# A change to a kernel

A Trainium2 kernel in Tile. Each change is traced through the code before it is run; then its result is given, and at the end why.

## The inputs

From the reference program:

~~~python
D_MODEL = 1024
BATCH = 1
SEQ = 1024
DEPTH = 1
GRID_W = 64
CTX_LEN = 256
CHUNK = 128
Q_BLOCK = 128
EPS = 1e-6
ROPE_THETA = 10000.0
N_MOD = 6
A_HEADS = 4
A_HEAD_DIM = 64
A_WIDTH = A_HEADS * A_HEAD_DIM
ATT_Q_HEADS = 8
ATT_KV_HEADS = 2
ATT_HEAD_DIM = 64
ATT_REP = ATT_Q_HEADS // ATT_KV_HEADS
ATT_WIDTH = ATT_Q_HEADS * ATT_HEAD_DIM
ATT_KV_WIDTH = ATT_KV_HEADS * ATT_HEAD_DIM
ATT_SCALE = ATT_HEAD_DIM ** -0.5
ROPE_AXIS_DIM = ATT_HEAD_DIM // 2
ROPE_AXIS_FREQS = ROPE_AXIS_DIM // 2
C_WIDTH = 256
D_MIX = A_WIDTH + ATT_WIDTH + C_WIDTH
D_FF = 2816
OFF_AU = 0
OFF_AV = OFF_AU + A_WIDTH
OFF_Q = OFF_AV + A_WIDTH
OFF_K = OFF_Q + ATT_WIDTH
OFF_V = OFF_K + ATT_KV_WIDTH
OFF_CB = OFF_V + ATT_KV_WIDTH
OFF_CC = OFF_CB + C_WIDTH
OFF_CH = OFF_CC + C_WIDTH
D_IN = OFF_CH + C_WIDTH
kernel_name = "hybrid_parallel_heads_diffusion_trunk"
_first_inputs = setup_inputs
~~~

The reference program's inputs, by name, type and shape:

~~~text
x: float32 [1, 1024, 1024]
c: float32 [1, 1024]
ctx: float32 [1, 256, 1024]
c_ctx: float32 [1024]
w_mod: float32 [1, 1024, 6144]
b_mod: float32 [1, 6144]
norm1_g: float32 [1, 1024]
w_in: float32 [1, 1024, 2048]
q_norm_g: float32 [1, 64]
k_norm_g: float32 [1, 64]
gmlp_w: float32 [1, 4, 128, 128]
gmlp_b: float32 [1, 4, 128]
conv_c_w: float32 [1, 3, 256]
w_out: float32 [1, 1024, 1024]
norm2_g: float32 [1, 1024]
ffn_up: float32 [1, 1024, 5632]
ffn_conv_w: float32 [1, 3, 5632]
ffn_down: float32 [1, 2816, 1024]
final_g: float32 [1024]
~~~

## The kernel

This version passes the check below. Parts that the changes do not touch are left out, as marked.

~~~python
from contextlib import ExitStack
import concourse.bass as bass
import concourse.tile as tile
from concourse import mybir
from concourse.masks import make_identity
from concourse._compat import with_exitstack
F32 = mybir.dt.float32
F32R = mybir.dt.float32r
AF = mybir.ActivationFunctionType
ALU = mybir.AluOpType
AX = mybir.AxisListType
PSUM = bass.MemoryType.PSUM
P = 128
# ... lines 14 to 25 stand in the diff
QD = 1
NQ = 1
PST = 3
GB0 = 10.3
AC0 = 11.3
WO0 = (11.5, 13, 15, 15.1)
X0 = ("c0 a0 b0 p0 e0 z0 a1 b1 p1 e1 z1", "c1 a2 b2 p2 e2 z2 a3 b3 p3 e3 z3", "")
# ... lines 33 to 49 left out
GF = (0, 1)
# ... lines 51 to 55 left out
MLAG = 8
# ... lines 57 to 67 left out
):
# ... lines 69 to 82 left out
    V, S = Engine("V", nc.vector), Engine("S", nc.scalar)
    G, T = Engine("G", nc.gpsimd), Engine("T", nc.tensor)
    def dma(o, i):
        return tc.keep_in_program_order(nc.sync.dma_start(o, i))
# ... lines 87 to 90 left out
    def pool(name, side=None):
        return tc.tile_pool(name=name, bufs=1, side=side, reuse_waits="tile")
    psb = {}
    def b1(name, n=512):
        pl, tag, bufs = psb["b1"]
        return pl.tile([P, n], F32, name=name, tag=tag, bufs=bufs)
    def b2(name):
        return psb["b2"].tile([P, 1024], F32, name=name, tag="b2", bufs=2)
    psp_ctx = ExitStack()
# ... lines 100 to 110 stand in the diff
    mhalf = const.tile([P, 16], F32, name="mhalf")
    G.memset(mhalf, -0.5)
    def rstd_gen(ss, n, width, pl, name, eng=V):
        v = pl.tile([P, width], F32, name=f"v_{name}", tag="rs_v", bufs=4)
        y = pl.tile([P, width], F32, name=f"y_{name}", tag="rs_y", bufs=4)
        t = pl.tile([P, width], F32, name=f"t_{name}", tag="rs_t", bufs=4)
# ... lines 117 to 134 left out
    at = 16
    small = []
    for nm, ap, n in (
        ("bm", b_mod, 48), ("n1", norm1_g, 8),
        ("n2", norm2_g, 8), ("cw", conv_c_w, 6), ("gb", gmlp_b, 4),
    ):
# ... lines 141 to 151 left out
    scT = const.tile([P, 8, 2], F32, name="scT")
# ... lines 153 to 160 left out
    modB = const.tile([P, KB, 2], F32, name="modB")
    mod2 = const.tile([P, 3, KB], F32, name="mod2")
    A2 = const.tile([P, KB], F32, name="A2")
    ones = const.tile([P, 2], F32, name="ones")
    V.memset(ones, 1.0)
    PASS = ((0, 0), (0, 1), (1, 0))
    def split3(hi, lo, src):
# ... lines 168 to 173 stand in the diff
    def vecs2():
        pv = b1("pv2")
        T.transpose(pv[:, 0:NV - 16], vr[0:NV - 16, :], ident[0:NV - 16, 0:NV - 16])
        V.tensor_copy(vT[:, 16:NV], pv[:, 0:NV - 16])
        bm = rows["bm"]
        V.tensor_scalar(bm1, vT[:, bm + 8:bm + 16], 1.0, None, ALU.add)
    sel = const.tile([4, 2], F32, name="sel")
    V.tensor_tensor(sel, ident[0:4, 0:2], ident[0:4, 2:4], ALU.add)
    def mod_tail(j, half, acc):
        for q in range(4):
            w_ = raw(f"w2_{j}{half}{q}").rearrange("p (k n) -> p k n", k=2)
            c0 = (2 + j) * D + half * 512
            dma(w_, w_mod[q * 256:(q + 1) * 256, c0:c0 + 512]
                .rearrange("(k p) n -> p k n", p=P))
            for kk in range(2):
                k = 2 * q + kk
                if k == 0:
                    G.tensor_scalar(acc, w_[:, kk, :], scT[:, k, 0:1], 1.0,
                                    ALU.mult, ALU.mult)
                else:
                    V.scalar_tensor_tensor(acc, w_[:, kk, :], scT[:, k, 0:1], acc,
# ... lines 195 to 209 stand in the diff
                         start=True, stop=True)
            b0 = rows["bm"] + 16 + 8 * j + 4 * half
            V.tensor_tensor(mod2[:, j, 4 * half:4 * half + 4],
                            pm_[:, 0:8].rearrange("p (q t) -> p q t", t=2)[:, :, 0],
                            vT[:, b0:b0 + 4], ALU.add)
        mlast.append(last)
    mlast = []
    def mod_run(js, acc, lag):
        n, at = 0, []
        for j in js:
            for half in range(2):
                for _ in mod_tail(j, half, acc(f"mac{j}{half}")):
                    n += 1
                    yield
                    if at and n >= at[0] + lag:
                        at.pop(0)
                        mlast.pop(0)()
                at.append(n)
        while mlast:
            n += 1
            yield
            if n >= at[0] + lag:
                at.pop(0)
                mlast.pop(0)()
    def fill(n):
        for _ in range(n):
            next(mfill, None)
    tps = {}
    Qt = [[None, None], [None, None]]
    Kt = [None, None]
    def scores(tb, g):
        hf, i = tb // 4, tb % 4
        pl = []
        st = sm[(2 * tb + g) % 4]
        box = {}
# ... lines 245 to 253 left out
        def lat_mm(h, n):
            if n == 0:
                box["sl"] = tps["pst"].tile([P, NT], F32, name=f"sl{tb}{g}{h}", tag="sl", bufs=2)
            sl = box["sl"]
# ... lines 258 to 263 left out
        def top(h):
            V.tensor_reduce(v(0, h), box["sl"], axis=AX.X, op=ALU.max, negate=True)
            V.tensor_tensor(v(2, h), v(0, h), v(1, h), ALU.min)
            box["sl", h] = box["sl"]
        def soft(h):
            if h == 0:
                if (tb, g) == (0, 0):
                    box["pc"] = raw("pc00").rearrange("p (h n) -> p h n", h=4)
                else:
                    box["pc"] = tps["tp"].tile([P, 4, NC_], F32, name=f"pc{tb}{g}", tag="pc",
# ... lines 274 to 280 stand in the diff
            S.activation(box["pc"][:, h, :], box["sc"][:, h % 2, :], AF.Exp, bias=v(2, h),
                         accum_out=v(4, h))
        def norm(h):
            V.tensor_tensor(v(5, h), v(3, h), v(4, h), ALU.add)
            V.reciprocal(v(6, h), v(5, h))
            for t_ in (box["pc"][:, h, :], pl[h + 1]):
                G.tensor_scalar(t_, t_, v(6, h), 1.0, ALU.mult, ALU.mult)
        ops = {"c": ctx_mm, "a": lambda h: lat_mm(h, 0), "b": lambda h: lat_mm(h, 1),
               "p": top, "e": soft, "z": norm}
        def item(t):
            for o in t.split():
                ops[o[0]](int(o[1]))
# ... lines 293 to 302 stand in the diff
            return wk.tile([P, 2, 256], F32R, name=name, tag="ws", bufs=12)
        def w1k(name, n=256, dt=F32, tag="w1k", bufs=6):
# ... lines 305 to 311 stand in the diff
            return [t_[:, j, :] for j in range(2)]
        def norm_x(*a):
            for _ in norm_gen(*a):
                pass
        def norm_gen(tiles, at, nm, sq, sc):
            n = len(tiles)
            jnk = {e: wk.tile([P, 1024], mybir.dt.bfloat16, name=f"jnk{nm}{e}", tag="ws", bufs=12)
                   for e in sorted(set(sq))}
            for i, t_ in enumerate(tiles):
                acc = ss1[:, at + i:at + i + 1]
# ... lines 322 to 324 left out
                    V.scalar_tensor_tensor(jnk["V"], t_, 1.0, t_, ALU.mult, ALU.mult,
                                           accum_out=acc)
            yield
            rg = rstd_gen(ss1[:, at:at + n], D, n, wk, f"x{nm}")
# ... lines 329 to 331 left out
            for i, t_ in enumerate(tiles):
                if sc[i] == "S":
                    S.activation(t_, t_, AF.Copy, scale=r[:, i:i + 1])
# ... lines 335 to 342 stand in the diff
        tmph = {}
        def x_tr(nm, tiles, kb):
            pt = b1(f"pt{nm}{kb}")
            for i, t_ in enumerate(tiles):
                T.transpose(pt[:, i * P:(i + 1) * P], t_[:, kb * P:(kb + 1) * P], ident)
# ... lines 348 to 354 stand in the diff
            if on_pool == "G":
                G.tensor_scalar(hi, tmp, 1.0, 1.0, ALU.mult, ALU.mult)
            elif on_pool == "V":
                V.tensor_copy(hi, tmp)
            else:
                S.copy(hi, tmp)
            sub_lo(lo, tmp, hi)
# ... lines 362 to 383 left out
        c4 = wk.tile([P, KB, 4], F32R, name="c4")
        S.copy(c4[:, :, 0:2], scT)
# ... lines 386 to 392 stand in the diff
                    .rearrange("(k p) n -> p k n", p=P))
            wraw[kb] = wt
        whl = {}
        def gsplit(kb, j):
# ... lines 397 to 403 stand in the diff
        def gemv(kb):
            if kb in GF:
                pm = b1(f"pm{kb}")
                pj = pm[0:2, 0:256].rearrange("p (j n) -> p j n", j=2)
                for k in range(KB):
                    T.matmul(pj, scT[:, k, :], wraw[kb][:, :, k, :],
                             start=k == 0, stop=k == KB - 1)
# ... lines 411 to 418 left out
        def mod_kb(kb, pm):
            n, sl = (2, ident[0:2, 0:2]) if kb in GF else (4, sel)
# ... lines 421 to 425 left out
            V.tensor_scalar(modB[:, kb, :], pm[:, 256:258], vec("bm", kb), None, ALU.add)
# ... lines 427 to 454 left out
        def kk(kb):
# ... lines 456 to 479 left out
        for t in range(2, KB + 2):
# ... lines 481 to 496 left out
            if t == WKV:
                w_kv, wrest = w_group(1024, w_raw)
                for k in range(t - 1):
                    kk(k)
            if t > WKV:
                if t == WKV + 1:
                    wrest()
                kk(t - 2)
# ... lines 505 to 511 stand in the diff
        dma(gqk[:, 1, :], k_norm_g.partition_broadcast(P))
        V.tensor_scalar(gqk[:, 0, :], gqk[:, 0, :], 0.125, None, ALU.mult)
# ... lines 514 to 520 stand in the diff
                                gqk[:, i, :].unsqueeze(1).broadcast_to([P, 8, 64]), ALU.mult)
                for a in range(2):
# ... lines 523 to 525 left out
                    G.tensor_tensor(hv(rt[:, i, 1]), hv(csn[:, 1]),
                                    gs.unsqueeze(1).broadcast_to([P, 8, 2, 16]), ALU.mult)
# ... lines 528 to 569 left out
        def kv_post(pre, nm, tb, kdst):
# ... lines 571 to 576 left out
            def tail():
                pk = b1(f"pk{nm}")
                for g in range(2):
                    T.transpose(pk[:, g * P:(g + 1) * P], kd[:, g * P:(g + 1) * P], ident)
# ... lines 581 to 583 left out
            pend.append(tail)
        def k_lat(tb):
# ... lines 586 to 604 stand in the diff
            if kb < KB:
                px = x_tr("b", xt[1], kb)
                h_evac("b", px, 512, kb, 0, hsl(1, kb, 0), hsl(1, kb, 1), HI1[kb])
            elif kb - KB < CX:
                c_x(kb - KB)
# ... lines 610 to 615 left out
        for kb in range(CX, 2):
            c_x(kb)
        kv_post(*chains.pop(0))
        for tb in range(4, 8):
# ... lines 620 to 623 left out
        for kb in range(2, KB + 2):
# ... lines 625 to 634 left out
        for tb in range(2):
            pre = kv_pre(pts[tb], f"c{tb}", VC[:, tb])
            chains.append((pre, f"c{tb}", None, k_ctx(tb)))
        def d_part(pt, w, j, hf, kbs):
            for kb in kbs:
                for a, b in PASS:
# ... lines 641 to 647 stand in the diff
            pts = [b1(f"p{nm}{j}{hf}") for j, hf in QUAD[:2]]
            for kbs in (range(4), range(4, KB)):
# ... lines 650 to 657 left out
        def t_run(nm, w, n):
            pts = [b1(f"p{nm}{tb}", 256) for tb in range(n)]
            for kbs in (range(4), range(4, KB)):
# ... lines 661 to 664 left out
                        yield pts[tb]
            for tb in range(n, 8):
# ... lines 667 to 673 stand in the diff
                nxt()
            S.copy(ch[:, j, hf * 512:(hf + 1) * 512], pt)
            if chains:
                kv_post(*chains.pop(0))
# ... lines 678 to 680 left out
        def q_group(g, nxt, nxt_col):
            res, mids = None, []
# ... lines 683 to 689 stand in the diff
                hg = head_rope(*pre, 4, 0, f"q{g}{tb}", tb)
                q3, rb = next(hg)
# ... lines 692 to 708 left out
                pend.append(q_tail)
                if tb == 5:
                    res = w_group(nxt_col)
            if mids:
# ... lines 713 to 719 stand in the diff
            flush(2 - i if i < 2 else 0)
            sl = ch[:, j, hf * 512:(hf + 1) * 512]
            V.tensor_tensor(sl, sl, pt, ALU.mult)
            fill(FILL)
            if hf == 1:
                z, y = ch[:, j, :], cmT[:, j, :]
                V.tensor_scalar(y, z, vec("cw", 2 + j), None, ALU.mult)
                V.scalar_tensor_tensor(y[:, 1:], z[:, :-1], vec("cw", j), y[:, 1:],
                                       ALU.mult, ALU.add)
                V.scalar_tensor_tensor(y[:, :-1], z[:, 1:], vec("cw", 4 + j), y[:, :-1],
                                       ALU.mult, ALU.add)
# ... lines 731 to 739 stand in the diff
            S.activation(vv, pt, AF.Gelu_apprx_tanh)
            v3 = vv.rearrange("p (h d) -> p h d", h=4)
            mu = wk.tile([P, 4], F32, name=f"mu{tb}", tag="ssq", bufs=6)
            V.tensor_reduce(mu, v3, axis=AX.X, op=ALU.add)
            V.tensor_scalar(mu, mu, -1.0 / 64, None, ALU.mult)
            V.tensor_tensor(v3, v3, mu.unsqueeze(2).broadcast_to([P, 4, 64]), ALU.add)
# ... lines 746 to 756 left out
        for tb, pt in enumerate(t_run("av", w_av, NAV)):
# ... lines 758 to 766 left out
        while lns:
            for g_ in list(lns):
                if next(g_, 1):
# ... lines 770 to 776 stand in the diff
                w_cb, nxt = w_group(1280)
            if tb == 7:
                nxt()
            if tb == 3:
                gwT = [ws(f"gwT{l}").rearrange("p a n -> p (a n)") for l in range(2)]
                pg = b1("pg")
# ... lines 783 to 785 left out
        for h in range(4):
            pt = b1(f"pgm{h}")
            for i, (a, b) in enumerate(PASS):
                T.matmul(pt, gwT[a][:, h * P:(h + 1) * P],
                         (vh, vl)[b][:, h].rearrange("p c d -> p (c d)"),
                         start=i == 0, stop=i == 2)
# ... lines 792 to 798 stand in the diff
                T.transpose(pt[:, i * P:(i + 1) * P], u[:, hf * 4 + i, j * P:(j + 1) * P], ident)
            S.copy(aT[:, j, hf * 512:(hf + 1) * 512], pt)
        for j, hf in QUAD:
            a_tr(j, hf)
        QUAD[1:3] = QUAD[2:0:-1]
        for i, ((j, hf), pt) in enumerate(zip(QUAD, d_run("cb", w_cb))):
            sl = cmT[:, j, hf * 512:(hf + 1) * 512]
            V.tensor_tensor(sl, sl, pt, ALU.mult)
            if i == 1:
# ... lines 808 to 810 left out
                pst = tps["pst"] = ps_ctx.enter_context(
                    tc.tile_pool(name="pst", bufs=1, space=PSUM, reuse_waits="tile"))
# ... lines 813 to 816 left out
    gbp = ctx.enter_context(tc.tile_pool(name="gbp", bufs=1, side="right", reuse_waits="tile"))
    gB = [gbp.tile([P, 1024], F32, name="gB0", tag="gB0", bufs=1), None]
    def make_gB0():
        for half in range(2):
            pb = b1(f"pgb0{half}")
# ... lines 822 to 827 left out
    def make_acm(hf, tiles):
        for i, src in ((0, aT), (2, cmT)):
            split3(tiles[0][:, i:i + 2, :], tiles[1][:, i:i + 2, :],
                   src[:, :, hf * 512:(hf + 1) * 512])
        acm[hf] = tiles
    wos = []
    def w_out_part(i):
        n2, q = i // 4, i % 4
        r = raw(f"wo{i}").rearrange("p (k n) -> p k n", k=2)
        dma(r, w_out[q * 256:(q + 1) * 256, n2 * 512:(n2 + 1) * 512]
# ... lines 838 to 852 stand in the diff
            box = {}
            def tr_step(kb):
# ... lines 855 to 863 left out
            def av_step(kb):
                if kb == AVF:
                    box["acc"] = pst.tile([P, 512], F32, name=f"acc{tb}{g}", tag="acc", bufs=1)
                acc = box["acc"]
# ... lines 868 to 871 left out
            def fin(_):
                acc = box["acc"]
# ... lines 874 to 887 left out
        for n in range(len(prog), 20 * len(prog)):
            u_, at = n // len(prog), n % len(prog)
# ... lines 890 to 902 left out
    def psum_main():
        ps_ctx.close()
        psm = ctx.enter_context(tc.tile_pool(name="psm", bufs=1, space=PSUM, reuse_waits="tile"))
        psb["b1"] = (psm, "b1", 8)
    drp = ctx.enter_context(tc.tile_pool(name="drp", bufs=1, space=bass.MemoryType.DRAM))
    xf = ctx.enter_context(pool("xf", "right"))
# ... lines 909 to 931 stand in the diff
    def mixl(kb, l, tb):
        hf, i = tb // 4, tb % 4
        if kb < 2:
            t_ = acm[hf][l][:, kb, :]
        elif kb < 6:
            t_ = att[hf][l][:, kb - 2, :]
        else:
            t_ = acm[hf][l][:, kb - 4, :]
        return t_[:, i * P:(i + 1) * P]
    def o_mm(n2, tb):
        pt = b1(f"po{n2}{tb}")
        for kb in range(KB):
            w_ = wos[4 * n2 + kb // 2]
            for a, b in PASS:
                T.matmul(pt, mixl(kb, a, tb), w_[:, b, kb % 2, :],
                         start=kb == 0 and a == b, stop=kb == KB - 1 and a == 1)
        sl = x1(tb)[:, n2 * 512:(n2 + 1) * 512]
        V.tensor_tensor(sl, sl, pt, ALU.add)
    rs2 = {}
    xs = {}
    def stats2(tb):
# ... lines 953 to 959 stand in the diff
    def h_raw(hf, kb, dst):
        pt = b1(f"p2_{hf}{kb}")
        for i in range(4):
# ... lines 963 to 971 stand in the diff
        else:
            S.copy(hi, src)
        sub_lo(lo, src, hi)
    raw0 = [None, None]
# ... lines 976 to 1012 stand in the diff
            rs.append(r)
        return rs[0][:, 0], rs[1][:, 0], rs[0][:, 1], rs[1][:, 1]
    class Pair:
        def __init__(self, n):
            self.n = n
            self.ps, self.m, self.w = {}, {}, {}
# ... lines 1019 to 1023 left out
        def split(self, k, src):
            t_ = self.w[k] = w4(f"w{k}_{self.n}", [P, 2, 4, P])
            S.copy(t_[:, 0], src)
            sub_lo(t_[:, 1], src, t_[:, 0])
        def load(self):
            if self.a is None:
                self.a = dict(zip(("A11", "A12", "A21", "A22"), up_load(self.n)))
        def prep(self):
            if self.sum:
                return
            self.load()
            a_ = self.a
            self.weights("M1", True)
            s1 = self.sum["M5"] = self.s("S1")
            G.tensor_tensor(s1, a_["A21"], a_["A22"], ALU.add)
            G.tensor_tensor(a_["A21"], a_["A11"], a_["A21"], ALU.subtract)
            G.tensor_tensor(a_["A11"], s1, a_["A11"], ALU.subtract)
            self.sum["M7"], self.sum["M6"] = a_["A21"], a_["A11"]
        def weights(self, k, first=False):
            if k in self.w:
                return
            if not first:
                self.prep()
            if k in self.w:
                return
            a_ = self.a
            if k == "M3":
                self.weights("M2")
                G.tensor_tensor(a_["A12"], a_["A12"], a_["A11"], ALU.subtract)
                self.sum[k] = a_["A12"]
            src = {"M1": "A11", "M2": "A12", "M4": "A22"}.get(k)
            self.split(k, a_[src] if src else self.sum[k])
# ... lines 1056 to 1058 left out
        def mm(self, k, steps=range(4)):
            self.weights(k)
            bk = self.BANK[k]
            if bk not in self.ps:
                self.ps[bk] = b1(f"p{bk}{self.n}")
            first = k in ("M1", "M6", "M5")
            ps, t_ = self.ps[bk], self.w[k]
            for i in steps:
                hm = Hm[self.RHS[k], i // 2]
                for a, b in PASS:
                    T.matmul(ps, t_[:, a, i, :], hm[:, i % 2, b, :],
                             start=first and i == 0 and a == b,
                             stop=i == 3 and a == 1, skip_group_check=not first)
            if 3 in steps:
# ... lines 1073 to 1079 stand in the diff
            S.copy(self.m["1"], self.ps["X"])
# ... lines 1081 to 1098 stand in the diff
            if n % 2:
# ... lines 1100 to 1106 stand in the diff
                V.scalar_tensor_tensor(y_[:, 1:], src[:, :-1], fcw[:, cb:cb + 1], y_[:, 1:],
                                       ALU.mult, ALU.add)
                V.scalar_tensor_tensor(y_[:, :-1], src[:, 1:], fcw[:, 88 + cb:89 + cb],
                                       y_[:, :-1], ALU.mult, ALU.add)
            S.activation(yg, yg, AF.Silu)
# ... lines 1112 to 1118 stand in the diff
            psum_main()
        if tb < PST:
            psb["b1"] = (pst, "sl", 2) if tb % 3 else (pst, "sc", 1)
        o_mm(0, tb)
        if tb >= OF0:
# ... lines 1124 to 1175 stand in the diff
        n, k = seq[at]
        if k == "M2" and n + 1 < NF:
# ... lines 1178 to 1183 stand in the diff
        g = t2(f"g{j}{hf}")
# ... lines 1185 to 1207 stand in the diff
    def d_mm(j, i, n2, tiles):
        if (i, n2) not in po:
            po[i, n2] = b1(f"pd{i}{n2}")
        gt, wt = tiles
        for a, b in PASS:
            T.matmul(po[i, n2], gt[:, a, i * P:(i + 1) * P], wt[:, b, n2 * 512:(n2 + 1) * 512],
# ... lines 1214 to 1224 stand in the diff
        r = rstd_from(ssf, D, 1, xf, f"fin{tb}")
        for n2 in range(2):
            cs = slice(n2 * 512, (n2 + 1) * 512)
            V.scalar_tensor_tensor(x1(tb)[:, cs], x1(tb)[:, cs], r, fg[:, cs],
                                   ALU.mult, ALU.mult)
            dma(out[tb * P:(tb + 1) * P, cs], x1(tb)[:, cs])
    ss7 = xf.tile([P, 3], F32, name="ss7")
    def final_half(n2, cs):
        sl = x1(7)[:, cs]
# ... lines 1234 to 1245 left out
    BOTH = [(i, n2) for i in range(4) for n2 in range(2)]
    last = []
    for j in range(NF):
        ts = early[j] if j < len(early) else d_load0(j)
        if j < 2 or j >= NF - 4:
            last.append(ts)
# ... lines 1252 to 1259 stand in the diff
                        d_mm(k, i, n2, last[k])
                last.clear()
        elif j < NF - 4:
            for i, n2 in BOTH:
                d_mm(j, i, n2, ts)
# ... lines 1265 to 1271 stand in the diff
        for k, ts in enumerate(last):
            d_mm(NF - 4 + k, i, n2, ts)
        evac(i, n2)
    late = []
    for j in range(NF):
        if j < NF - LATE:
# ... lines 1278 to 1284 stand in the diff
            final(j)
        if j < NF - LATE:
            for i, n2 in BOTH:
                d_mm(j, i, n2, ts)
        else:
            late.append(ts)
# ... lines 1291 to 1294 left out
        for n2 in range(2):
# ... lines 1296 to 1322 left out
def kernel(**inputs):
# ... lines 1324 to 1332 left out
    for name, a in data:
        arrays[f"in_{name}"] = a
        args.append(nc.dram_tensor(f"in_{name}", a.shape, mybir.dt.from_np(a.dtype),
                                   kind="ExternalInput").ap())
    args.append(nc.dram_tensor("out_x", (NT, D), F32, kind="ExternalOutput").ap())
# ... lines 1338 to 1341 left out
~~~

## The check

Each version is built for the chip and then run in the instruction-level simulator with its race detector on. The run must end, and the outputs must be finite and agree with the reference within bounds. A version can fail by a data race, a semaphore race, a deadlock, NaN or inf, wrong values, a read of memory that it has not written, or a refusal by the build. The simulator fills memory that was never written with NaN and refuses most reads of bytes that still belong to an earlier tile. Tile gives a tile its slot at its first write; tiles of one tag take their slots in the order in which the code first writes them, while other ready work may be reordered; a deadlock over slots is found when the kernel is built.

## Change 1, to the kernel above

~~~diff
--- before.py
+++ after.py
@@ -14,12 +14,13 @@
 D = 1024
 NT = 1024
 NC_ = 256
-NB8 = 18
 NT2 = 7
 NW4 = 7
-NWR = 3
+NWR = 6
 AHEAD = 3
 LATE = 6
+GW0 = 4
+RAMP = "M1_0 M1_1 H0 C0 H1 M1_2 C1 M2_0 S0 P2 H2 C2 S1 H3 M2_1 C3 M2_2 S2 S3"
 KB = 8
 DFF = 2816
 NF = DFF // P
@@ -100,11 +101,11 @@
     psb["b1"] = (psp_ctx.enter_context(tc.tile_pool(name="psp", bufs=1, space=PSUM)), "b1", 8)
     const = ctx.enter_context(tc.tile_pool(name="const", bufs=1))
     wrp = ctx.enter_context(tc.tile_pool(name="wrp", bufs=1))
-    big = ctx.enter_context(tc.tile_pool(name="big", bufs=1))
+    mxp = ctx.enter_context(tc.tile_pool(name="mxp", bufs=1))
     def raw(name):
         return wrp.tile([P, 1024], F32, name=name, tag="wr", bufs=NWR)
-    def b8(name, shape, dt=F32R):
-        return big.tile(shape, dt, name=name, tag="b8", bufs=NB8)
+    def mx(name, shape, dt=F32R):
+        return mxp.tile(shape, dt, name=name, tag="mx", bufs=8)
     ident = const.tile([P, P], F32, name="ident")
     make_identity(nc, ident)
     sm = [const.tile([P, 32], F32, name=f"sm{i}") for i in range(4)]
@@ -168,6 +169,8 @@
         S.copy(hi, src)
         sub_lo(lo, src, hi)
     kvq = ctx.enter_context(tc.tile_pool(name="kvq", bufs=1))
+    def kq(name, shape, dt=F32R):
+        return kvq.tile(shape, dt, name=name, tag="kq", bufs=7)
     KC = kvq.tile([P, 2, 2, NC_], F32R, name="KC", tag="kc", bufs=1)
     VC = kvq.tile([P, 2, 2, P], F32R, name="VC")
     bm1 = const.tile([P, KB], F32, name="bm1")
@@ -195,15 +198,6 @@
                                            ALU.mult, ALU.add)
             yield
         def last():
-            if j == 3:
-                pb = b1(f"pgb1{half}")
-                T.matmul(pb, ones[:, 0:1].broadcast_to([P, P]), acc, start=True, stop=True)
-                sl = t2(f"g2_{half}")
-                dma(sl, b_mod[40 + 4 * half:44 + 4 * half, :].rearrange("a n -> (a n)")
-                    .partition_broadcast(P))
-                V.tensor_tensor(sl, sl, pb, ALU.add)
-                dma(g2d[:, half * 512:(half + 1) * 512], sl)
-                return
             pm_ = b1(f"pm2_{j}{half}")
             for q in range(4):
                 T.matmul(pm_[:, 2 * q:2 * q + 2], acc[:, q * P:(q + 1) * P], ones,
@@ -274,7 +268,7 @@
                                                bufs=2)
                 pl.append(box["pc"])
             if h % 2 == 0:
-                box["pp"] = pp_tile(f"pp{tb}{g}{h}", h)
+                box["pp"] = hp.tile([P, 2, NT], F32, name=f"pp{tb}{g}{h}", tag="h0", bufs=4)
             p_ = box["pp"][:, h % 2, :]
             pl.append(p_)
             S.activation(p_, box.pop(("sl", h)), AF.Exp, bias=v(2, h), accum_out=v(3, h))
@@ -293,10 +287,6 @@
         return item, pl
     h_ctx = ExitStack()
     hp = h_ctx.enter_context(tc.tile_pool(name="hp", bufs=1))
-    def pp_tile(name, h):
-        if h:
-            return b8(name, [P, 2, NT], F32)
-        return hp.tile([P, 2, NT], F32, name=name, tag="h0", bufs=2)
     with ExitStack() as p_ctx:
         wk = p_ctx.enter_context(tc.tile_pool(name="wk", bufs=1))
         def ws(name):
@@ -305,7 +295,7 @@
             return wk.tile([P, n], dt, name=name, tag=tag, bufs=bufs)
         ss1 = wk.tile([P, 10], F32, name="ss1")
         def load_x(name, src, i):
-            t_ = b8(f"{name}{i}", [P, 2, 1024], F32)
+            t_ = kq(f"{name}{i}", [P, 2, 1024], F32)
             for j in range(2):
                 r0 = (2 * i + j) * P
                 dma(t_[:, j, :], src[r0:r0 + P, :])
@@ -335,8 +325,7 @@
                 else:
                     (V if sc[i] == "V" else G).tensor_scalar(t_, t_, r[:, i:i + 1], 1.0, ALU.mult,
                                                              ALU.mult)
-        hT = [[hp.tile([P, 4, 512], F32R, name=f"hT0_{i}", tag="h0", bufs=2) if i < 2 else
-               b8(f"hT0_{i}", [P, 4, 512]) for i in range(4)],
+        hT = [[hp.tile([P, 4, 512], F32R, name=f"hT0_{i}", tag="h0", bufs=4) for i in range(4)],
               [None] * 4]
         def hsl(half, kb, lo):
             return hT[half][2 * lo + kb // 4][:, kb % 4, :]
@@ -348,7 +337,7 @@
             return pt
         def h_evac(nm, pt, n, kb, who, hi, lo, on_pool):
             if kb % 4 == 0:
-                tmph[nm] = b8(f"tmp{nm}{kb}", [P, 4, 512], F32)
+                tmph[nm] = mx(f"tmp{nm}{kb}", [P, 4, 512], F32)
             tmp = tmph[nm][:, kb % 4, 0:n]
             S.activation(tmp, pt[:, 0:n], AF.Identity,
                          bias=modB[:, kb, who:who + 1], scale=modA[:, kb, who:who + 1])
@@ -386,7 +375,7 @@
         sub_lo(c4[:, :, 2:4], scT, c4[:, :, 0:2])
         wraw = {}
         def gemv_load(kb):
-            wt = b8(f"wm_{kb}", [P, 2, KB, P], F32)
+            wt = kq(f"wm_{kb}", [P, 2, KB, P], F32)
             for j in range(2):
                 w_ = wt[:, j]
                 dma(w_, w_mod[:, j * D + kb * P:j * D + (kb + 1) * P]
@@ -397,7 +386,7 @@
             if kb >= KB or kb in GF:
                 return
             if j == 0:
-                whl[kb] = [b8(f"wm{l}_{kb}", [P, KB, 2 * P]) for l in range(2)]
+                whl[kb] = [mx(f"wm{l}_{kb}", [P, KB, 2 * P]) for l in range(2)]
             hl = whl[kb]
             split3(hl[0][:, :, j * P:(j + 1) * P], hl[1][:, :, j * P:(j + 1) * P],
                    wraw[kb][:, j])
@@ -505,7 +494,7 @@
         order(ORD[2])
         load_b()
         xc = load_x("xc", cx, 0)
-        csg = b8("csn", [P, 2048], F32)
+        csg = mx("csn", [P, 2048], F32)
         csn = csg[:, 0:1024].rearrange("p (a b d) -> p a b d", a=2, b=8)
         gqk = csg[:, 1024:1152].rearrange("p (a d) -> p a d", a=2)
         dma(gqk[:, 0, :], q_norm_g.partition_broadcast(P))
@@ -514,7 +503,7 @@
         dma(csn[:, 0], cos_t.rearrange("(b p) d -> p b d", p=P))
         dma(csn[:, 1], sin_t.rearrange("(b p) d -> p b d", p=P))
         norm_b()
-        rt = b8("rt", [P, 2, 2, 8, 64], F32)
+        rt = mx("rt", [P, 2, 2, 8, 64], F32)
         def rope_tables():
             for i in range(2):
                 G.tensor_tensor(rt[:, i, 0], csn[:, 0],
@@ -586,19 +575,19 @@
             return lambda g: (Kt[g][:, 0, tb * P:(tb + 1) * P], Kt[g][:, 1, tb * P:(tb + 1) * P])
         def k_ctx(tb):
             return lambda g: (KC[:, g, 0, tb * P:(tb + 1) * P], KC[:, g, 1, tb * P:(tb + 1) * P])
-        Vt = b8("V", [P, 8, 2, P])
+        Vt = kq("V", [P, 8, 2, P])
         chains = []
         for tb in range(4):
             pre = kv_pre(pts[tb], f"l{tb}", Vt[:, tb])
             chains.append((pre, f"l{tb}", tb, k_lat(tb)))
         for i in range(4):
-            hT[1][i] = b8(f"hT1_{i}", [P, 4, 512])
+            hT[1][i] = mx(f"hT1_{i}", [P, 4, 512])
         pts = [b1(f"pkl{tb}", 256) for tb in range(4, 8)]
         hC = []
         def c_x(kb):
             if not hC:
-                Kt[:] = [b8(f"K{g}", [P, 2, 1024]) for g in range(2)]
-                hC.extend(b8(f"hC{i}", [P, KB, NC_]) for i in range(2))
+                Kt[:] = [kq(f"K{g}", [P, 2, 1024]) for g in range(2)]
+                hC.extend(kq(f"hC{i}", [P, KB, NC_]) for i in range(2))
             px = x_tr("c", xc, kb)
             h_evac("c", px, NC_, kb, 1, hC[0][:, kb, :], hC[1][:, kb, :], HI2[kb])
         for kb in range(KB + 2):
@@ -641,7 +630,7 @@
                     T.matmul(pt, w(kb, a)[:, j * P:(j + 1) * P], hsl(hf, kb, b),
                              start=kb == 0 and a == b, stop=kb == KB - 1 and a == 1)
         order("")
-        macc = b8("macc", [P, 4, 512], F32)
+        macc = mx("macc", [P, 4, 512], F32)
         mfill = mod_run((0,), lambda nm: macc[:, int(nm[-1]), :], 2)
         QUAD = [(j, hf) for j in range(2) for hf in range(2)]
         def d_run(nm, w):
@@ -667,7 +656,7 @@
                 pt = b1(f"p{nm}{tb}", 256)
                 tok_mm(pt, lhs_tok(tb), w)
                 yield pt
-        ch = b8("ch", [P, 2, 1024], F32)
+        ch = mx("ch", [P, 2, 1024], F32)
         w_q = [None, None]
         for i, ((j, hf), pt) in enumerate(zip(QUAD, d_run("ch", w_ch))):
             if i == 3:
@@ -683,7 +672,7 @@
             for tb, pt in enumerate(t_run(f"q{g}", w_q[g], NQ)):
                 hf, i = tb // 4, tb % 4
                 if i == 0:
-                    Qt[hf][g] = b8(f"Q{hf}{g}", [P, 4, 512])
+                    Qt[hf][g] = kq(f"Q{hf}{g}", [P, 4, 512])
                 if tb == 7:
                     res[1]()
                 pre = head_pre(pt, 4, f"q{g}{tb}")
@@ -713,7 +702,7 @@
                 mids.pop()()
             return res
         w_cc, nxt = q_group(0, nxt, 1536)
-        cmT = b8("cmT", [P, 2, 1024], F32)
+        cmT = mx("cmT", [P, 2, 1024], F32)
         for i, ((j, hf), pt) in enumerate(zip(QUAD, d_run("cc", w_cc))):
             if i == 3:
                 nxt()
@@ -731,9 +720,9 @@
             if i == 2:
                 w_q[1], nxt = w_group(768)
         w_av, nxt = q_group(1, nxt, 256)
-        vw = b8("vw", [P, 8, 256], F32)
-        vh = b8("vh", [P, 4, 8, 64])
-        vl = b8("vl", [P, 4, 8, 64])
+        vw = mx("vw", [P, 8, 256], F32)
+        vh = mx("vh", [P, 4, 8, 64])
+        vl = mx("vl", [P, 4, 8, 64])
         lns = []
         def ln(tb, pt):
             vv = vw[:, tb, :]
@@ -770,7 +759,7 @@
                     lns.remove(g_)
         gw = raw("gw").rearrange("p (k n) -> p k n", k=8)[:, 0:4, :]
         dma(gw, gmlp_w.rearrange("h p q -> p h q"))
-        u = b8("u", [P, 8, 256], F32)
+        u = mx("u", [P, 8, 256], F32)
         for tb, pt in enumerate(t_run("au", w_au, NAU)):
             S.activation(u[:, tb, :], pt, AF.Gelu_apprx_tanh)
             if tb == 5:
@@ -792,7 +781,7 @@
             uv = u[:, :, h * 64:(h + 1) * 64]
             V.scalar_tensor_tensor(uv, pt.rearrange("p (c d) -> p c d", c=8), vec("gb", h),
                                    uv, ALU.add, ALU.mult)
-        aT = b8("aT", [P, 2, 1024], F32)
+        aT = mx("aT", [P, 2, 1024], F32)
         def a_tr(j, hf):
             pt = b1(f"pa{j}{hf}")
             for i in range(4):
@@ -838,15 +827,15 @@
             .rearrange("(k p) n -> p k n", p=P))
         for kk in range(2):
             G.tensor_tensor(r[:, kk, :], r[:, kk, :], gB[0][:, n2 * 512:(n2 + 1) * 512], ALU.mult)
-        t_ = b8(f"wos{i}", [P, 2, 2, 512])
+        t_ = kq(f"wos{i}", [P, 2, 2, 512])
         split3(t_[:, 0], t_[:, 1], r)
         wos.append(t_)
     with t_ctx:
         t_ctx.push(h_ctx)
         tp = tps["tp"] = t_ctx.enter_context(pool("tp"))
-        att = [[b8(f"att{hf}{l}", [P, 4, 512]) for l in range(2)] for hf in range(2)]
+        att = [[mx(f"att{hf}{l}", [P, 4, 512]) for l in range(2)] for hf in range(2)]
         EV = [(GB0, make_gB0),
-              (AC0, lambda: make_acm(0, [b8(f"acm0{l}", [P, 4, 512]) for l in range(2)]))]
+              (AC0, lambda: make_acm(0, [mx(f"acm0{l}", [P, 4, 512]) for l in range(2)]))]
         EV += [(w, lambda: w_out_part(len(wos))) for w in WO0]
         def av(tb, g, pl):
             hf, i = tb // 4, tb % 4
@@ -909,23 +898,24 @@
     fx = ctx.enter_context(pool("fx"))
     ss2 = xf.tile([P, 8], F32, name="ss2")
     fcw = xf.tile([P, 132], F32, name="fcw")
+    def ex(name, shape, dt=F32R):
+        return fx.tile(shape, dt, name=name, tag="ex", bufs=3)
     def t2(name, shape=(P, 512), dt=F32):
         return fx.tile(list(shape), dt, name=name, tag="t2", bufs=NT2)
-    def wx(name):
-        return fx.tile([P, 1024], F32, name=name, tag="wx", bufs=3)
     def w4(name, shape, dt=F32R):
         return fx.tile(shape, dt, name=name, tag="w4", bufs=NW4)
     x1t = [None] * 4
     def x1(tb):
-        return x1t[tb // 2][:, tb % 2, :]
+        t_ = x1t[tb // 2]
+        return t_[tb % 2] if isinstance(t_, list) else t_[:, tb % 2, :]
     x1d = [drp.tile([P, 1024], F32, name=f"x1d{tb}") for tb in range(8)]
-    g2d = drp.tile([P, 1024], F32, name="g2d")
     gud = [drp.tile([P, 1024], F32, name=f"gud{j}") for j in range(NF)]
-    make_acm(1, [b8(f"acm1{l}", [P, 4, 512]) for l in range(2)])
+    make_acm(1, [ex(f"acm1{l}", [P, 4, 512]) for l in range(2)])
     def load_x1(tb):
         if tb < 8:
             if tb % 2 == 0:
-                x1t[tb // 2] = b8(f"x1_{tb}", [P, 2, 1024], F32)
+                x1t[tb // 2] = ((mx if tb else ex)(f"x1_{tb}", [P, 2, 1024], F32) if tb < 6 else
+                                [w4(f"x1_{t_}", [P, 1024], F32) for t_ in (6, 7)])
             dma(x1(tb), x[tb * P:(tb + 1) * P, :])
     load_x1(0)
     load_x1(1)
@@ -953,7 +943,6 @@
         jk = t2(f"jk{tb}", (P, 1024), mybir.dt.bfloat16)
         S.activation(jk, x1(tb), AF.Square, accum_out=ss2[:, tb:tb + 1])
         rs2[tb] = rstd_from(ss2[:, tb:tb + 1], D, 1, xf, f"n2_{tb}")
-        dma(x1d[tb], x1(tb))
     def norm2(tb, xh):
         V.tensor_scalar(xh, x1(tb), rs2[tb], None, ALU.mult)
         xs[tb] = xh
@@ -963,9 +952,11 @@
             T.transpose(pt[:, i * P:(i + 1) * P], xs[4 * hf + i][:, kb * P:(kb + 1) * P], ident)
         S.activation(dst, pt, AF.Identity, bias=mod2[:, 1, kb:kb + 1], scale=A2[:, kb:kb + 1])
     Hm = {}
+    HPOOL = {"B11": (mx, mx), "B21": (mx, mx), "B22": (mx, kq), "T1": (mx, kq), "T2": (ex, ex),
+             "T3": (mx, kq), "T4": (kq, kq)}
     def h_split(m, i, src, on):
         if i % 2 == 0:
-            Hm[m, i // 2] = b8(f"H{m}_{i}", [P, 2, 2, 512])
+            Hm[m, i // 2] = HPOOL[m][i // 2](f"H{m}_{i}", [P, 2, 2, 512])
         hi, lo = [Hm[m, i // 2][:, i % 2, l, :] for l in range(2)]
         if on == "G":
             G.tensor_scalar(hi, src, 1.0, 1.0, ALU.mult, ALU.mult)
@@ -976,37 +967,36 @@
     def h_first(kb):
         i, s_ = kb // 2, kb % 2
         if kb % 4 == 0:
-            raw0[i // 2] = b8(f"raw0_{i}", [P, 2, 2, 512], F32)
+            raw0[i // 2] = (mx if i else ex)(f"raw0_{i}", [P, 2, 2, 512], F32)
         dst = raw0[i // 2][:, i % 2, s_, :]
         h_raw(0, kb, dst)
         h_split(("B11", "B21")[s_], i, dst, "G")
     ht = {}
     def h_second(i):
         if i % 2 == 0:
-            t_ = b8(f"ht{i}", [P, 4, 512], F32)
-            ht[i] = [t_[:, q, :] for q in range(4)]
+            ht[i] = [t2(f"ht{i}{q}") for q in range(3)]
         else:
             t_ = [kvq.tile([P, 2, 512], F32, name=f"hta{i}", tag="kc", bufs=1),
                   gbp.tile([P, 2, 512], F32, name=f"htb{i}", tag="gB0", bufs=1)]
-            ht[i] = [t_[q // 2][:, q % 2, :] for q in range(4)]
+            ht[i] = [t_[q // 2][:, q % 2, :] for q in range(3)]
         for s_ in range(2):
             h_raw(1, 2 * i + s_, ht[i][s_])
     def h_comb(i):
         b11, b21 = [raw0[i // 2][:, i % 2, s_, :] for s_ in range(2)]
-        b12, (c1, c3) = ht[i][0:2], ht[i][2:4]
+        b12, c1 = ht[i][0:2], ht[i][2]
         h_split("B22", i, b12[1], "S")
         V.tensor_tensor(c1, b12[0], b11, ALU.subtract)
         h_split("T1", i, c1, "S")
         V.tensor_tensor(c1, b12[1], c1, ALU.subtract)
         h_split("T2", i, c1, "S")
-        G.tensor_tensor(c3, b12[1], b12[0], ALU.subtract)
-        h_split("T3", i, c3, "G")
+        G.tensor_tensor(b12[0], b12[1], b12[0], ALU.subtract)
+        h_split("T3", i, b12[0], "G")
         G.tensor_tensor(c1, b21, c1, ALU.subtract)
         h_split("T4", i, c1, "S")
     def up_load(n):
         rs = []
         for s_ in range(2):
-            r = (raw(f"wu{n}_0") if s_ == 0 else wx(f"wu{n}_1")).rearrange("p (c i n) -> p c i n", c=2, n=P)
+            r = raw(f"wu{n}_{s_}").rearrange("p (c i n) -> p c i n", c=2, n=P)
             for c_, cb in enumerate((n, NF + n)):
                 dma(r[:, c_], ffn_up[:, cb * P:(cb + 1) * P]
                     .rearrange("(i s p) n -> s p i n", p=P, s=2)[s_])
@@ -1073,7 +1063,7 @@
                 getattr(self, "after_" + k)()
         def uu(self):
             if self.u is None:
-                self.u = b8(f"u{self.n}", [P, 2, 1024], F32)
+                self.u = (ex, kq, mx, kq)[self.n % 4](f"u{self.n}", [P, 2, 1024], F32)
             return self.u
         def after_M1(self):
             self.m["1"] = t2(f"m1_{self.n}")
@@ -1081,18 +1071,18 @@
         def after_M2(self):
             S.copy(self.uu()[:, 0, 0:512], self.ps["X"])
         def after_M6(self):
-            self.m["u2"] = t2(f"u2_{self.n}")
-            V.tensor_tensor(self.m["u2"], self.m["1"], self.ps["Y"], ALU.add)
+            V.tensor_tensor(self.uu()[:, 0, 512:1024], self.m["1"], self.ps["Y"], ALU.add)
         def after_M5(self):
             pass
         def after_M7(self):
-            u3 = t2(f"u3_{self.n}")
-            V.tensor_tensor(u3, self.m["1"], self.ps["Y"], ALU.add)
-            V.tensor_tensor(self.uu()[:, 1, 512:1024], u3, self.ps["Z"], ALU.add)
+            c22 = self.uu()[:, 1, 512:1024]
+            V.tensor_tensor(c22, self.m["1"], self.ps["Y"], ALU.add)
+            V.tensor_tensor(c22, c22, self.ps["Z"], ALU.add)
         def after_M4(self):
             V.tensor_tensor(self.uu()[:, 1, 0:512], self.m["1"], self.ps["Y"], ALU.add)
         def after_M3(self):
-            V.tensor_tensor(self.uu()[:, 0, 512:1024], self.m["u2"], self.ps["Z"], ALU.add)
+            c12 = self.uu()[:, 0, 512:1024]
+            V.tensor_tensor(c12, c12, self.ps["Z"], ALU.add)
             self.finish()
         def finish(self):
             n, u_ = self.n, self.u
@@ -1100,7 +1090,7 @@
                 ya = kvq.tile([P, 1024], F32, name=f"ya{n}", tag="kc", bufs=1)
                 yg = gbp.tile([P, 1024], F32, name=f"yg{n}", tag="gB0", bufs=1)
             else:
-                y = b8(f"y{n}", [P, 2, 1024], F32)
+                y = kq(f"y{n}", [P, 2, 1024], F32)
                 ya, yg = y[:, 0, :], y[:, 1, :]
             for cb, y_, src in ((NF + n, yg, u_[:, 1, :]), (n, ya, u_[:, 0, :])):
                 S.activation(y_, src, AF.Copy, scale=fcw[:, 44 + cb:45 + cb])
@@ -1112,7 +1102,11 @@
             G.tensor_tensor(ya, ya, yg, ALU.mult)
             dma(gud[n], ya)
     pr = [Pair(n) for n in range(NF)]
-    mfill = mod_run((1, 2, 3), lambda nm: t2(nm), MLAG)
+    mfill = mod_run((1, 2), lambda nm: t2(nm), MLAG)
+    def pair_begin(n):
+        pr[n].weights("M1", True)
+        pr[n].weights("M2", True)
+        pr[n].prep()
     for tb in range(8):
         load_x1(tb + 2)
         if tb == PST:
@@ -1124,52 +1118,82 @@
             fill(OFILL)
         if tb in WOT:
             w_out_part(len(wos))
-    fcr = wx("fcr").rearrange("p (h n) -> p h n", h=8)[0:66]
+    fcr = w4("fcr", [P, 1024], F32).rearrange("p (h n) -> p h n", h=8)[0:66]
     for hh in range(2):
         dma(fcr[:, hh, :], ffn_conv_w[hh * 66:(hh + 1) * 66, :])
+    for n in range(2):
+        pr[n].load()
     for tb in range(4):
         o_mm(1, tb)
         stats2(tb)
         fill(OFILL)
+        if tb < 2:
+            pair_begin(tb)
+    fill(99)
     V.scalar_tensor_tensor(A2, mod2[:, 2, :], 1.0, vT[:, rows["n2"]:rows["n2"] + 8],
                            ALU.add, ALU.mult)
-    for n in range(2):
-        pr[n].load()
-    for n in range(2):
-        pr[n].weights("M1", True)
-        pr[n].weights("M2", True)
-        pr[n].prep()
-    xh0 = [b8(f"xh0{i}", [P, 2, 1024], F32) for i in range(2)]
+    pr[2].load()
+    pf = b1("pf")
+    for hh in range(2):
+        T.transpose(pf[:, hh * 66:(hh + 1) * 66], fcr[:, hh, :], ident[0:66, 0:66])
+    V.tensor_copy(fcw, pf[:, 0:132])
+    xh0 = [kq(f"xh0{i}", [P, 2, 1024], F32) for i in range(2)]
     for i in range(4):
         norm2(i, xh0[i // 2][:, i % 2, :])
+        dma(x1d[i], x1(i))
     for tb in range(4, 8):
         o_mm(1, tb)
         stats2(tb)
         if tb > 4:
             for kb in range((tb - 5) * 3, min(8, (tb - 4) * 3)):
                 h_first(kb)
-    fill(99)
-    xh1 = [b8(f"xh1{i}", [P, 2, 1024], F32) for i in range(2)]
+    xh1 = [kq(f"xh1{i}", [P, 2, 1024], F32) for i in range(2)]
     for i in range(4):
         norm2(4 + i, xh1[i // 2][:, i % 2, :])
-    for i, (n, k) in enumerate(((0, "M1"), (1, "M1"), (0, "M2"), (1, "M2"))):
-        h_second(i)
-        pr[n].mm(k)
-        h_comb(i)
-    pf = b1("pf")
-    for hh in range(2):
-        T.transpose(pf[:, hh * 66:(hh + 1) * 66], fcr[:, hh, :], ident[0:66, 0:66])
-    V.tensor_copy(fcw, pf[:, 0:132])
-    for i in range(4):
+        dma(x1d[4 + i], x1(4 + i))
+    def m65(i):
         for n in range(2):
             for k in ("M6", "M5"):
                 pr[n].mm(k, range(i, i + 1))
-    seq = [(0, "M7"), (1, "M7"), (2, "M1"), (2, "M6"), (0, "M4"), (0, "M3"), (2, "M5"),
-           (1, "M4"), (1, "M3"), (2, "M2"), (2, "M7")]
+    for k in RAMP.split():
+        if k[0] == "M":
+            n = int(k[3])
+            pr[n].weights(k[:2], n == 2)
+            pr[n].mm(k[:2])
+        else:
+            {"H": h_second, "C": h_comb, "S": m65, "P": pair_begin}[k[0]](int(k[1]))
+    seq = [(0, "M7"), (1, "M7"), (2, "M6"), (0, "M4"), (0, "M3"), (2, "M5"), (1, "M4"),
+           (1, "M3"), (2, "M7")]
     for n in range(3, NF):
         seq += [(n, "M1"), (n, "M6"), (n, "M5"), (n - 1, "M4"), (n - 1, "M3"), (n, "M2"),
                 (n, "M7")]
     seq += [(NF - 1, "M4"), (NF - 1, "M3")]
+    gacc = []
+    gw = []
+    def gate_load(i):
+        half, q = i // 4, i % 4
+        if q == 0:
+            gacc.append(t2(f"gacc{half}"))
+        w_ = w4(f"wg{i}", [P, 1024], F32).rearrange("p (k n) -> p k n", k=2)
+        c0 = 5 * D + half * 512
+        dma(w_, w_mod[q * 256:(q + 1) * 256, c0:c0 + 512].rearrange("(k p) n -> p k n", p=P))
+        gw.append(w_)
+    def gate_mac(i):
+        half, q = i // 4, i % 4
+        for kk in range(2):
+            k = 2 * q + kk
+            if k == 0:
+                V.tensor_scalar(gacc[half], gw[i][:, kk, :], scT[:, k, 0:1], None, ALU.mult)
+            else:
+                V.scalar_tensor_tensor(gacc[half], gw[i][:, kk, :], scT[:, k, 0:1], gacc[half],
+                                       ALU.mult, ALU.add)
+    def gate_end(half):
+        bm = w4(f"gbm{half}", [P, 512], F32)
+        dma(bm, b_mod[40 + 4 * half:44 + 4 * half, :].rearrange("a n -> (a n)")
+            .partition_broadcast(P))
+        pb = b1(f"pgb1{half}")
+        T.matmul(pb, ones[:, 0:1].broadcast_to([P, P]), gacc[half], start=True, stop=True)
+        V.tensor_tensor(gacc[half], bm, pb, ALU.add)
     def up_step(at):
         for n_, k_ in seq[at:at + AHEAD]:
             pr[n_].weights(k_)
@@ -1178,6 +1202,12 @@
             pr[n + 1].prep()
         if k == "M4" and n + 3 < NF:
             pr[n + 3].load()
+        if k == "M4" and 0 <= n - GW0 < 8:
+            gate_load(n - GW0)
+        if k == "M6" and 0 <= n - GW0 - 2 < 8:
+            gate_mac(n - GW0 - 2)
+        if k == "M3" and n - GW0 in (10, 11):
+            gate_end(n - GW0 - 10)
         pr[n].mm(k)
     jo = None
     def d_load(j, hf, gt, wt):
@@ -1185,23 +1215,18 @@
         dma(g, gud[j][:, hf * 512:(hf + 1) * 512])
         S.copy(gt[:, 0, :], g)
         sub_lo(gt[:, 1, :], g, gt[:, 0, :])
-        r = (raw, wx)[j % 2](f"wd{j}{hf}")
+        r = raw(f"wd{j}{hf}")
         dma(r, ffn_down[j * P:(j + 1) * P, :])
-        G.tensor_tensor(r, r, gB[1], ALU.mult)
         S.copy(wt[:, 0, :], r)
         sub_lo(wt[:, 1, :], r, wt[:, 0, :])
         return gt, wt
     def wd_tile(j, hf):
-        return b8(f"wd{j}{hf}", [P, 2, 1024])
+        return mx(f"wd{j}{hf}", [P, 2, 1024])
     def d_load0(j):
         return d_load(j, 0, w4(f"gt{j}0", [P, 2, 512]), wd_tile(j, 0))
     early = []
     for at in range(len(seq) - 2):
         up_step(at)
-        if seq[at] == (NF - 1, "M1"):
-            gl2 = b8("gl2", [P, 2, 1024], F32)
-            gB[1] = gl2[:, 0, :]
-            dma(gB[1], g2d)
         if seq[at] in ((NF - 1, "M1"), (NF - 1, "M6"), (NF - 1, "M5"), (NF - 2, "M4")):
             early.append(d_load0(len(early)))
     po = {}
@@ -1214,11 +1239,13 @@
                      start=j == 0 and a == b, stop=j == NF - 1 and a == 1)
     def x1_load(tb):
         if tb % 2 == 0:
-            x1t[tb // 2] = b8(f"x1r_{tb}", [P, 2, 1024], F32)
+            x1t[tb // 2] = kq(f"x1r_{tb}", [P, 2, 1024], F32)
         dma(x1(tb), x1d[tb])
     def evac(tb, n2):
         sl = x1(tb)[:, n2 * 512:(n2 + 1) * 512]
-        V.tensor_tensor(sl, sl, po.pop((tb % 4, n2)), ALU.add)
+        tm = t2(f"ev{tb}{n2}")
+        V.tensor_tensor(tm, po.pop((tb % 4, n2)), gacc[n2], ALU.mult)
+        (G if tb < 4 else V).tensor_tensor(sl, sl, tm, ALU.add)
     def final(tb):
         ssf = xf.tile([P, 1], F32, name=f"ssf{tb}", tag="ssf", bufs=2)
         S.activation(jo[:, 1, :], x1(tb), AF.Square, accum_out=ssf)
@@ -1252,8 +1279,8 @@
         if j < 2:
             for i, n2 in BOTH[:5]:
                 d_mm(j, i, n2, ts)
-                if j == 0 and (i, n2) in ((0, 1), (1, 1)):
-                    up_step(len(seq) - 2 + i)
+                if j == 0 and (i, n2) in ((1, 0), (2, 0)):
+                    up_step(len(seq) - 3 + i)
             if j == 1:
                 for i, n2 in BOTH[5:]:
                     for k in range(2):
@@ -1265,7 +1292,7 @@
         if j == NF - 8:
             for tb in range(4):
                 x1_load(tb)
-            jo = b8("jo", [P, 2, 1024], F32)
+            jo = kq("jo", [P, 2, 1024], F32)
             fg = jo[:, 0, :]
             dma(fg, final_g.partition_broadcast(P))
     for i, n2 in BOTH:
@@ -1278,7 +1305,7 @@
             gt = w4(f"gt{j}1", [P, 2, 512])
         else:
             if (j - NF + LATE) % 2 == 0:
-                g2 = b8(f"gl{j}", [P, 2, 2, 512])
+                g2 = ex(f"gl{j}", [P, 2, 2, 512])
             gt = g2[:, (j - NF + LATE) % 2]
         ts = d_load(j, 1, gt, wd_tile(j, 1))
         if j < 4:
~~~

### Trace

1. The hunks in order:
 - Constants: `NB8` goes, `NWR` goes 3→6, and `GW0` and `RAMP` appear.
 - Pool `big` (18 × 8 KiB) becomes `mx` (8), `kq` (7) and later `ex` (3).
 - `mod_tail` loses the j=3 branch.
 - `pp_tile` goes; `h0` has 4 slots, for both `pp` and `hT0`.
 - All `b8` names move to `mx` or `kq`, and `att`, `acm0` and `wos` move too.
 - `wx` and `g2d` go, and `x1` of 6 and 7 moves to `w4`.
 - `stats2` loses its `x1d` store, which moves behind `norm2`.
 - `HPOOL` places the H tiles, and `ht` shrinks to three parts.
 - `up_load` uses only `raw`, `uu` rotates over pools, and `after_M6/M7/M3` work in place in `u`.
 - `mod_run` takes (1, 2), the `RAMP` loop replaces the fixed order, and `seq` is shortened.
 - `gate_load/mac/end` are added, `gB[1]` goes, and `evac` multiplies by `gacc`.
 - The last two `up_step` calls move.

2. Space. Front phase, from the printed tags: old 144 + 16 (`h0`) + 12 (`wr`) = 172 KiB; new 64 + 56 + 32 + 24 = 176 KiB. Growth is 4 KiB. Back phase: old 144 + 12 + 12 (`wx`) = 168; new 120 + 24 (`ex`) + 24 = 168. The total cannot be formed, since several `const` and `wk` tiles are among the left-out lines. This remains a small residual risk.

3. `kq` in the front. Do seven slots hold? `xa` is 2, with `wm` rotating beside it; then `xb` 2, `xc` 1, `V` 1. `K` (2) and `hC` (2) are first written by `c_x`, reached at `kb >= KB`, after all `x_tr("b", ...)`, so `xb` is free: 1+1+2+2 = 6. Then `V`, `K` 2 and `Q` 4 make exactly 7, with `hC` and `xc` spent. `wos0` and `wos1` at 11.5 and 13 take `Q[0][*]`, last read at unit 7. `wos2` and `wos3` wait for the last scores of `g` = 0, which need nothing of `wos`. Closed.

4. `mx` in the front. Worst places: `rt`, `hT1` 4, `macc`, `ch`, `cmT` = 8; then `hT1` 4, `cmT`, `vw`, `vh`, `vl` = 8, which needs `rt`, `ch` and `macc` finished. `u` takes `vw`'s slot after the layer norms drain (`while lns`). The end of `macc`'s use depends on fills in left-out lines. Then `cmT`, `aT`, `att` 4, `acm0` 2 = 8. Closed on the printed lines.

5. `h0`. Each unit writes two `pp` tiles. Formerly the h=0 tile had 2 slots, so at most two units were in flight; four slots in the order h0, h2, h0, h2 allow the same two. Closed.

6. Output phase. `ex`: `acm1` 2 + `x1_0` = 3. `mx`: `att` 4 + `acm0` 2 + `x1_2` + `x1_4`; the last two take `aT` and `cmT`, whose final reader is `make_acm(1, ...)`, issued before. `raw0_0` in `ex` needs `x1_0` gone: `norm2(0)`, `norm2(1)` and their `x1d` stores precede `h_first(0)`. During `h_first`, `mx` holds `x1_4`, `att[1]` 2, `B11` 2, `B21` 2 and `raw0_2` = 8, with `acm0` and `att[0]` finished at `o_mm(1, 3)`. `kq`: `wos4..7` plus `xh0` 2 = 6; `xh1` comes after `o_mm(1, 7)`. Closed.

7. `w4`, seven slots: `x1_6`, `x1_7`, `fcr`, M1/M2 of pair 0, M1/M2 of pair 1 = 7. Does the next tile, M1 of pair 2, find a slot? It is made in `RAMP`, after `pf` has read `fcr` and after M1_0 and M1_1. Closed. `raw`: pairs 0 and 1 take 4, leaving 2 for `w2_` tiles, each freed by its accumulate; `pr[2].load()` follows `fill(99)`. Pair 3 loads at (0, M4), where the lookahead `seq[3:6]` has already split M4 and M3 of pair 0. Closed.

8. `RAMP` data. M1 needs only `B11`; S0 follows C0, S1 follows C1, S2 follows C2, S3 follows C3. `raw0_0` is last read in C1, before M2_0 writes `u0` in `ex`: `T2_0`, `u0`, `T2_2` = 3. At C2 `kq` has `xh1` 2, `T4_0`, and `B22_2`, `T1_2`, `T3_2`, `T4_2` = 7. `u1` comes after H3 frees `xh1`. At C0 `mx` has 5 + `B22_0`, `T1_0`, `T3_0` = 8, and `u2` is written by M2_2 after C3 frees `raw0_2`. Exact but closed.

9. PSUM in `RAMP`. After S0 opens: X1, X2, Y0, Z0, Y1, Z1 = 6, and H2 adds two, 8 in all. X0 ends at M2_0. A strict rotation would bind Y1 to X1, whose M2_1 is later; slots are given from those free, so h tiles' banks serve. M2 continues X because `first` covers M1, M6, M5 only; each X owns a bank, so no other start flag clears its bits, the hazard the Trainium skill's page "PSUM — Partial Sum Buffer" describes. Closed.

10. Arithmetic. M6 leaves m1+Y in C12's place, and M3 adds Z (M5+M3). M7 gives m1+Y+Z while Z is M5 only. `h_comb` overwrites `b12[0]` after `c1` has read it; `c1` then runs T1, T2, T4 as before. `ht[i]` has indices 0..2 only. `seq` drops (2, M1) and (2, M2), both done in `RAMP`; pair 3's `prep` is reached through `weights`. Each VectorE sum has one PSUM input. Closed.

11. `u` and `y` in the steady state. H holds 7 `mx`, 5 `kq`, 2 `ex`, leaving 1, 2, 1. Odd n: `u` in `kq`; the even `y` is the second `kq` tile. Even n alternate `ex` and `mx`, with four pairs between reuses. Closed.

12. The gate. `gate_load(i)` runs at (i+4, M4) and `gate_mac(i)` at (i+6, M6), so loads precede reads for i = 0..7; the ends fall at n = 14 and 15, after the last mac at n = 13. It holds one `w4` and two `t2`. `gacc[half]` starts with a plain write at k == 0. With `po` times `gacc` in `evac`, scaling the product's columns equals scaling `wd`'s. Closed.

13. The tail. `wd0` takes the spare `mx` slot, `wd1` and `wd2` take `B11` after M1 of 21, `wd3` takes `T1_0` after M5 of 21. `up_step(len(seq) - 3 + i)` with i = 1, 2 gives len−2 and len−1. Banks: Y and Z plus up to five `po` = 7. `x1r` and `jo` in `kq` come at NF−8, after H is dead. `gl` takes 3 `ex`. Closed.

14. Weighing: every printed tag count closes, several at exactly the slot number, which speaks for deliberate fitting. The residual risks are 4 KiB more in the front and the unseen end of `macc`. The riskiest new access is `u2` in the eighth `mx` slot, closed by C3 standing before M2_2 in `RAMP`. The forecast is a pass.

Verdict before the run: it passes the check (chance of passing: 77 in 100).

### Result

The version passed the check.

## Why change 1 passed

A near version deadlocked:

~~~text
DeadlockException: Deadlock detected!
Tile acm10_6290 (needed by I-6292, InstTensorCopy from kernel.py::78) is waiting for a slot of tag 'mx' of pool 'mxp' (bufs=8); all of that tag's slots are held by aT_3097, acm00_5190, acm01_5191, att00_3305, att01_3306, att10_3307, att11_3308, cmT_1796.
Tile wos7_6451 (needed by I-6452, InstTensorCopy from kernel.py::78) is waiting for a slot of tag 'kq' of pool 'kvq' (bufs=7); all of that tag's slots are held by wos0_5249, wos1_5529, wos2_5906, wos3_5936, wos4_6331, wos5_6365, wos6_6400.
[cut]
~~~

From that version to this one:

~~~diff
--- before.py
+++ after.py
@@ -21,5 +21,5 @@
 LATE = 6
 GW0 = 4
-RAMP = "M1_0 M1_1 H0 C0 H1 M1_2 M2_0 C1 S0 P2 H2 C2 S1 H3 M2_1 C3 M2_2 S2 S3"
+RAMP = "M1_0 M1_1 H0 C0 H1 M1_2 C1 M2_0 S0 P2 H2 C2 S1 H3 M2_1 C3 M2_2 S2 S3"
 KB = 8
 DFF = 2816
@@ -911,9 +911,9 @@
     x1d = [drp.tile([P, 1024], F32, name=f"x1d{tb}") for tb in range(8)]
     gud = [drp.tile([P, 1024], F32, name=f"gud{j}") for j in range(NF)]
-    make_acm(1, [mx(f"acm1{l}", [P, 4, 512]) for l in range(2)])
+    make_acm(1, [ex(f"acm1{l}", [P, 4, 512]) for l in range(2)])
     def load_x1(tb):
         if tb < 8:
             if tb % 2 == 0:
-                x1t[tb // 2] = (ex(f"x1_{tb}", [P, 2, 1024], F32) if tb < 6 else
+                x1t[tb // 2] = ((mx if tb else ex)(f"x1_{tb}", [P, 2, 1024], F32) if tb < 6 else
                                 [w4(f"x1_{t_}", [P, 1024], F32) for t_ in (6, 7)])
             dma(x1(tb), x[tb * P:(tb + 1) * P, :])
@@ -953,5 +953,5 @@
         S.activation(dst, pt, AF.Identity, bias=mod2[:, 1, kb:kb + 1], scale=A2[:, kb:kb + 1])
     Hm = {}
-    HPOOL = {"B11": (mx, mx), "B21": (mx, mx), "B22": (mx, kq), "T1": (mx, kq), "T2": (mx, ex),
+    HPOOL = {"B11": (mx, mx), "B21": (mx, mx), "B22": (mx, kq), "T1": (mx, kq), "T2": (ex, ex),
              "T3": (mx, kq), "T4": (kq, kq)}
     def h_split(m, i, src, on):
@@ -968,5 +968,5 @@
         i, s_ = kb // 2, kb % 2
         if kb % 4 == 0:
-            raw0[i // 2] = ex(f"raw0_{i}", [P, 2, 2, 512], F32)
+            raw0[i // 2] = (mx if i else ex)(f"raw0_{i}", [P, 2, 2, 512], F32)
         dst = raw0[i // 2][:, i % 2, s_, :]
         h_raw(0, kb, dst)
@@ -1064,5 +1064,5 @@
         def uu(self):
             if self.u is None:
-                self.u = (kq if self.n % 2 else ex)(f"u{self.n}", [P, 2, 1024], F32)
+                self.u = (ex, kq, mx, kq)[self.n % 4](f"u{self.n}", [P, 2, 1024], F32)
             return self.u
         def after_M1(self):
~~~

The place that could most easily have broken is the hand-over from attention to output. `mx` then holds `aT`, `cmT`, four `att` and two `acm0` tiles, all eight slots. `make_acm(1, ...)` is the last reader of `aT` and `cmT`, so its two tiles cannot come from their `mx` slots. The line that keeps it right is `make_acm(1, [ex(f"acm1{l}", ...)])`. With `x1_0` it fills the three `ex` slots; `x1_2` and `x1_4` take the `mx` slots of `aT` and `cmT` afterwards.

The near version had `mx(f"acm1{l}", ...)` there, and its message lists exactly those eight holders against `acm10`. `att[0]` and `acm0` end only with `o_mm(1, 3)`, which reads `wos4` to `wos7`. `wos7` needs one of the seven `kq` slots, all held by `wos0` to `wos6`. The first four of these end with `o_mm(0, 7)`, which reads `acm[1]`. That closes the cycle and explains the second message line. In this version `acm1` is written at once, so `o_mm(0, 7)` frees `wos0` for `wos7`.

The deciding rule comes from the message and the check's text: a tile waits for a slot of its tag until a holder is released. The build found the deadlock, so no near program existed to run.

On a chip. No chip run of this version is shown, and a pass in the simulator leaves that open.

The trace in hindsight. Step 6 decided it: "`ex`: `acm1` 2 + `x1_0` = 3", with `x1_2` and `x1_4` behind `make_acm(1, ...)`. The eight holders in the message confirm the end of step 4.

Step 1 is false in "All `b8` names move to `mx` or `kq`": the diff puts `hT0` and `pp` in `h0`, `acm1`, `x1_0`, `raw0_0`, the `T2` tiles, `gl` and some `u` in `ex`, and the even `ht` in `t2`.

Step 3 is false in "`K` (2) and `hC` (2) are first written by `c_x`": `c_x` only creates `Kt`; `hC` is written there through `h_evac`, while `K` is likely written in `kv_post`'s tail.

Step 14 claims more than the trace had shown in "every printed tag count closes": `t2` (`NT2 = 7`) was not totalled, and step 6 counted `wos4..7` without asking how the eighth `wos` tile gets one of seven `kq` slots.

Step 13 rested on the left-out `RHS` map, step 9 on `BANK`, step 4 on the fills. The pass settles the space doubt and the end of `macc`.

To carry over. When one pool is split into smaller tags, list the holders at each hand-over and check that a new tile never needs a slot of its own source, directly or through another full tag such as `kq` here.
